# A change to a kernel

A Trainium2 kernel in Tile for eight cores. Each change is traced through the code before it is run; then its result is given, and at the end why.

## The inputs

From the reference program:

~~~python
D_MODEL = 1024
BATCH = 1
SEQ = 2048
DEPTH = 1
CHUNK = 64
D_MIX = D_MODEL
LRU_WIDTH = D_MIX // 2
LRU_HEADS = 8
LRU_HEAD_DIM = LRU_WIDTH // LRU_HEADS
CONV_WIDTH = 4
LRU_C = 8.0
POOL_WIDTH = D_MIX - LRU_WIDTH
POOL_WINDOWS = (2, 4, 8, 16)
POOL_GROUPS = len(POOL_WINDOWS)
POOL_GROUP_DIM = POOL_WIDTH // POOL_GROUPS
D_IN = 2 * LRU_WIDTH + POOL_WIDTH
D_FF = ((8 * D_MODEL // 3 + 255) // 256) * 256
EPS = 1e-6
kernel_name = "hybrid_rglru_multiscale_pool_swiglu"
_first_inputs = setup_float32
_narrow_inputs = setup_float32
~~~

The reference program's inputs, by name, type and shape, before any split over the cores:

~~~text
x: bfloat16 [1, 2048, 1024]
norm_mix_g: bfloat16 [1, 1024]
w_in: bfloat16 [1, 1024, 1536]
conv_w: bfloat16 [1, 4, 512]
conv_b: bfloat16 [1, 512]
gate_a_w: bfloat16 [1, 8, 64, 64]
gate_a_b: bfloat16 [1, 512]
gate_x_w: bfloat16 [1, 8, 64, 64]
gate_x_b: bfloat16 [1, 512]
lru_lambda: bfloat16 [1, 512]
pool_w: bfloat16 [1, 4, 128, 128]
pool_b: bfloat16 [1, 512]
pool_scale: bfloat16 [1, 512]
norm_lru_g: bfloat16 [1, 512]
norm_pool_g: bfloat16 [1, 512]
w_out: bfloat16 [1, 1024, 1024]
norm_ffn_g: bfloat16 [1, 1024]
ffn_w1: bfloat16 [1, 1024, 2816]
ffn_w3: bfloat16 [1, 1024, 2816]
ffn_w2: bfloat16 [1, 2816, 1024]
final_norm_g: bfloat16 [1024]
~~~

## The kernel

This version passes the check below. Lines that stand in the diff are not repeated here, as marked.

~~~python
import numpy as np
# ... lines 2 to 11 stand in the diff
HALO = 16
TH = T + HALO
D = 1024
KD = 8
FF = 2816
# ... lines 17 to 22 stand in the diff
    tab = np.zeros((8, P, NCST), np.float32)
    for pid in range(8):
        tab[pid, :, 0] = 1.0 if pid > 0 else 0.0
        pos = pid * T + np.arange(HALO)
        for g, w in enumerate(WINDOWS):
            tab[pid, :, 1 + g * 16:1 + (g + 1) * 16] = w / np.minimum(pos + 1, w)
        for t in range(4):
            for r in range(8):
                m = 1.0 if r < pid else 0.0
                c = t * 8 + r
                tab[pid, :, 65 + c] = 0.0 if r == 0 else m
# ... lines 34 to 336 stand in the diff
~~~

## The check

Each version is built for the chip and then run in the instruction-level simulator with its race detector on. The run must end, and the outputs must be finite and agree with the reference within bounds. A version can fail by a data race, a semaphore race, a deadlock, NaN or inf, wrong values, a read of memory that it has not written, or a refusal by the build. The simulator fills memory that was never written with NaN and refuses most reads of bytes that still belong to an earlier tile. Tile gives a tile its slot at its first write; tiles of one tag take their slots in the order in which the code first writes them, while other ready work may be reordered; a deadlock over slots is found when the kernel is built.

## Change 1, to the kernel above

~~~diff
--- before.py
+++ after.py
@@ -2,10 +2,14 @@
 import concourse.bass as bass
 import concourse.tile as tile
 from concourse import mybir
+from concourse.libnrt import PhysicalAddress, logical_to_physical_core_id
+from concourse.kernels.custom_comms.operand import get_peer_info
+from contextlib import ExitStack
 F32 = mybir.dt.float32
 BF16 = mybir.dt.bfloat16
 ACT = mybir.ActivationFunctionType
 ALU = mybir.AluOpType
+ENG = mybir.EngineType
 GROUPS = [list(range(8))]
 P = 128
 T = 256
@@ -17,6 +21,7 @@
 KF = 22
 WINDOWS = (2, 4, 8, 16)
 NCST = 1 + 64 + 96
+NSEND = 8
 def input_shard_spec():
     return {}
 def _table():
@@ -34,303 +39,442 @@
                 tab[pid, :, 97 + c] = 0.0 if r == 0 else 1.0 - m
                 tab[pid, :, 129 + c] = m
     return tab
+def _route(arm):
+    base = arm.logical - arm.logical % 8
+    ph = logical_to_physical_core_id(base, arm.node_id_4, trn_type="TRN2")
+    dst = PhysicalAddress.from_phys(ph, node_id=arm.pa.node_id)
+    peer = get_peer_info(arm.pa, dst)
+    assert dst.rid == arm.pa.rid
+    engines = [e for e in range(16) if peer.peer_dma_mask >> e & 1][:NSEND]
+    assert len(engines) == NSEND
+    return arm.logical % 8, peer.peer_pid, peer.peer_routing_id, sum(1 << e for e in engines)
+def _send(tc, cc, sems, dst, src):
+    for arm in tc.SwitchCoreId([ENG.Pool], n=512):
+        rank, pnc, rid, mask = _route(arm)
+        if rank:
+            cc.remote_dma(dst[:, rank, :], src, remote_sem=sems[rank // 4], pid=pnc, routing_id=rid, dma_engine_mask=mask)
+        else:
+            cc.wait_inc(sems[0], 3 * NSEND, acquire=[dst[:, 1:4, :]])
+            cc.wait_inc(sems[1], 4 * NSEND, acquire=[dst[:, 4:8, :]])
 def kernel(tc, ins, outs):
+    with ExitStack() as st:
+        _kernel(tc, ins, outs, st)
+def _kernel(tc, ins, outs, st):
     nc = tc.nc
+    V, A, PE, G = nc.vector, nc.scalar, nc.tensor, nc.gpsimd
     out = outs[0]
     x = ins["x"]
     pid = nc.sync.partition_id()
     ident_d = nc.inline_tensor(np.eye(P, dtype=np.float32), name="ident_tab")
     tab_d = nc.inline_tensor(_table(), name="core_tab")
-    from contextlib import ExitStack
-    with ExitStack() as st:
-        wpool = st.enter_context(tc.sbuf_pool(name="wpool", bufs=1))
-        cpool = st.enter_context(tc.sbuf_pool(name="cpool", bufs=1))
-        early = ExitStack()
-        lp = early.enter_context(tc.sbuf_pool(name="lp", bufs=1))
-        ps = st.enter_context(tc.psum_pool(name="ps", bufs=4))
-        acc_p = st.enter_context(tc.psum_pool(name="accp", bufs=1))
-        def mm(shape, dt=F32, name="mm"):
-            return ps.tile(shape, dt, name=name, tag="mm")
-        xt = [cpool.tile([P, D], BF16, name=f"xt{t}") for t in range(2)]
-        xh = cpool.tile([HALO, D], BF16, name="xh")
-        xf = x[0]
+    wpool = st.enter_context(tc.sbuf_pool(name="wpool", bufs=1))
+    cpool = st.enter_context(tc.sbuf_pool(name="cpool", bufs=1))
+    early = ExitStack()
+    lp = early.enter_context(tc.sbuf_pool(name="lp", bufs=1))
+    ps = st.enter_context(tc.psum_pool(name="ps", bufs=4))
+    acc_p = st.enter_context(tc.psum_pool(name="accp", bufs=1))
+    st.enter_context(tc.manual_schedule(engines={ENG.PE, ENG.Activation, ENG.DVE}))
+    def mm(shape, dt=F32, name="mm"):
+        return ps.tile(shape, dt, name=name, tag="mm")
+    def ac(i, shape, dt=F32, name="ac"):
+        return acc_p.tile(shape, dt, name=f"{name}_{i}", tag=f"acc{i}")
+    xt = [cpool.tile([P, D], BF16, name=f"xt{t}") for t in range(2)]
+    xh = cpool.tile([HALO, D], BF16, name="xh")
+    xf = x[0]
+    for t in range(2):
+        nc.sync.dma_start(out=xt[t][:], in_=xf[bass.ds(pid * T + t * P, P), :])
+    hoff = (pid + 7) % 8 * T + (T - HALO)
+    nc.sync.dma_start(out=xh[:], in_=xf[bass.ds(hoff, HALO), :])
+    cst = cpool.tile([P, NCST], F32, name="cst")
+    nc.sync.dma_start(out=cst[:], in_=tab_d[bass.ds(pid, 1), :, :].rearrange("o p c -> (o p) c"))
+    ident_f = cpool.tile([P, P], F32, name="ident_f")
+    A.dma_start(out=ident_f[:], in_=ident_d[:, :])
+    prm = [cpool.tile([40, P], BF16, name="prm0"), cpool.tile([24, P], BF16, name="prm1")]
+    where = {}
+    def param(i, r0, nm, n, eng):
+        src = ins[nm][0]
+        src = src.flatten() if len(src.shape) > 1 else src
+        eng.dma_start(out=prm[i][r0:r0 + n, :], in_=src.rearrange("(n c) -> n c", c=P))
+        where[nm] = (i, r0)
+        return r0 + n
+    r0 = 0
+    for nm, n in (("norm_mix_g", 8), ("conv_w", 16), ("conv_b", 4), ("gate_a_b", 4), ("gate_x_b", 4), ("lru_lambda", 4)):
+        r0 = param(0, r0, nm, n, A)
+    ga = cpool.tile([P, 4, P], BF16, name="ga")
+    gx = cpool.tile([P, 4, P], BF16, name="gx")
+    V.memset(ga[:], 0.0)
+    V.memset(gx[:], 0.0)
+    for gt, nm in ((ga, "gate_a_w"), (gx, "gate_x_w")):
+        src = ins[nm][0].rearrange("(t e) i j -> e i t j", e=2)
+        for e in range(2):
+            G.dma_start(out=gt[e * 64:(e + 1) * 64, :, e * 64:(e + 1) * 64], in_=src[e])
+    r0 = 0
+    for nm, n in (("pool_b", 4), ("pool_scale", 4), ("norm_pool_g", 4), ("norm_lru_g", 4), ("norm_ffn_g", 8)):
+        r0 = param(1, r0, nm, n, G)
+    pw = cpool.tile([P, 4, P], BF16, name="pw")
+    G.dma_start(out=pw[:], in_=ins["pool_w"][0].rearrange("g c d -> c g d"))
+    w_in = [lp.tile([P, KD, 512], BF16, name=f"w_in{b}") for b in range(3)]
+    def load_w_in(b, k0, k1):
+        nc.sync.dma_start(out=w_in[b][:, k0:k1, :],
+                          in_=ins["w_in"][0][k0 * P:k1 * P, b * 512:(b + 1) * 512].rearrange("(k p) c -> p k c", p=P))
+    load_w_in(0, 0, 4)
+    load_w_in(0, 4, 8)
+    load_w_in(2, 0, 8)
+    load_w_in(1, 0, 8)
+    w_out = wpool.tile([P, 8, D], BF16, name="w_out")
+    for b in (1, 0):
+        nc.sync.dma_start(out=w_out[:, b * 4:b * 4 + 4, :],
+                          in_=ins["w_out"][0][b * 512:(b + 1) * 512, :].rearrange("(k p) c -> p k c", p=P))
+    fcol = [0, 256, 768, 1280, 1792, 2304, 2816]
+    w13 = []
+    for i in range(6):
+        a, b = fcol[i], fcol[i + 1]
+        t13 = wpool.tile([P, 2, KD, b - a], BF16, name=f"w13_{i}")
+        for j, nm in enumerate(("ffn_w1", "ffn_w3")):
+            nc.sync.dma_start(out=t13[:, j], in_=ins[nm][0][:, a:b].rearrange("(k p) c -> p k c", p=P))
+        w13.append(t13)
+    gfin = cpool.tile([P, D], BF16, name="gfin")
+    nc.sync.dma_start(out=gfin[:], in_=ins["final_norm_g"][None, :].broadcast_to([P, D]))
+    warm = cpool.tile([P, 512], BF16, name="warm")
+    V.memset(warm[:], 0.0)
+    eps = cpool.tile([P, 1], F32, name="eps")
+    V.memset(eps[:], 1e-6)
+    ones = cpool.tile([P, 1], BF16, name="ones")
+    V.memset(ones[:], 1.0)
+    zeros = cpool.tile([P, T], F32, name="zeros")
+    V.memset(zeros[:], 0.0)
+    ssx = cpool.tile([P, 8], F32, name="ssx")
+    V.memset(ssx[:], 1.0)
+    junk = cpool.tile([P, 1], F32, name="junk")
+    A.activation(junk[:], eps[:], ACT.Sqrt)
+    wps = mm([P, 512], F32, "warm_ps")
+    for i in range(12):
+        PE.matmul(wps[:], lhsT=warm[:, 0:P], rhs=warm[:], start=True, stop=True)
+    ident = cpool.tile([P, P], BF16, name="ident")
+    V.tensor_copy(ident[:], ident_f[:])
+    sqa = cpool.tile([P, D], BF16, name="sqa")
+    sqv = cpool.tile([P, D], BF16, name="sqv")
+    rsx = cpool.tile([P, 3], F32, name="rsx")
+    dg = [cpool.tile([P, P], BF16, name=f"dg{t}") for t in range(2)]
+    dgh = cpool.tile([HALO, HALO], BF16, name="dgh")
+    H = 512
+    pc = [cpool.tile([P, 40], F32, name="pc0"), cpool.tile([P, 24], F32, name="pc1")]
+    def params_t(i):
+        n = (40, 24)[i]
+        pp_ = mm([P, n], BF16, f"prm_ps{i}")
+        PE.transpose(pp_[:], prm[i][:], ident[:n, :n])
+        V.tensor_copy(pc[i][:], pp_[:])
+    def col(nm, j):
+        i, r = where[nm]
+        return pc[i][:, r + j:r + j + 1]
+    def cols(nm, n):
+        i, r = where[nm]
+        return pc[i][:, r:r + n]
+    def halves(t):
+        A.activation(sqa[:, 0:H], xt[t][:, 0:H], ACT.Square, accum_out=ssx[:, 2 * t:2 * t + 1])
+        V.scalar_tensor_tensor(sqv[:, 0:H], xt[t][:, H:], 1.0, xt[t][:, H:], ALU.mult, ALU.mult,
+                               accum_out=ssx[:, 2 * t + 1:2 * t + 2])
+    def rstd_diag(t):
+        V.tensor_tensor(ssx[:, 2 * t:2 * t + 1], ssx[:, 2 * t:2 * t + 1], ssx[:, 2 * t + 1:2 * t + 2], ALU.add)
+        A.activation(rsx[:, t:t + 1], ssx[:, 2 * t:2 * t + 1], ACT.Sqrt, bias=eps[:], scale=1.0 / D)
+        V.reciprocal(rsx[:, t:t + 1], rsx[:, t:t + 1])
+        V.tensor_scalar(dg[t][:], ident[:], rsx[:, t:t + 1], None, ALU.mult)
+    hT = lp.tile([P, KD, TH], BF16, name="hT")
+    def spread(src, diag, dst, gain, i0):
+        n = diag.shape[-1]
+        tps = [ac(i0 + j, [P, 4, n], F32, "tp") for j in range(2)]
+        for k in range(KD):
+            PE.matmul(tps[k // 4][:, k % 4, :], lhsT=src[:, k * P:(k + 1) * P], rhs=diag, start=True, stop=True)
+        V.tensor_tensor(dst[:, 0:4, :], tps[0][:], cols(gain, 4).unsqueeze(2).broadcast_to([P, 4, n]), ALU.mult)
+        for k in range(4, 8):
+            A.activation(dst[:, k, :], tps[1][:, k - 4, :], ACT.Copy, scale=col(gain, k))
+    halves(0)
+    halves(1)
+    rstd_diag(0)
+    params_t(0)
+    spread(xt[0][:], dg[0][:], hT[:, :, HALO:HALO + P], "norm_mix_g", 0)
+    rstd_diag(1)
+    A.activation(sqa[:HALO, :], xh[:], ACT.Square, accum_out=ssx[:HALO, 4:5])
+    A.activation(rsx[:, 2:3], ssx[:, 4:5], ACT.Sqrt, bias=eps[:], scale=1.0 / D)
+    spread(xt[1][:], dg[1][:], hT[:, :, HALO + P:], "norm_mix_g", 2)
+    V.reciprocal(rsx[:, 2:3], rsx[:, 2:3])
+    V.tensor_tensor(rsx[:, 2:3], rsx[:, 2:3], cst[:, 0:1], ALU.mult)
+    V.tensor_scalar(dgh[:], ident[:HALO, :HALO], rsx[:HALO, 2:3], None, ALU.mult)
+    tph = mm([P, KD, HALO], F32, "tph")
+    for k in range(KD):
+        PE.matmul(tph[:, k, :], lhsT=xh[:, k * P:(k + 1) * P], rhs=dgh[:], start=True, stop=True)
+    V.tensor_tensor(hT[:, :, 0:HALO], tph[:], cols("norm_mix_g", 8).unsqueeze(2).broadcast_to([P, KD, HALO]), ALU.mult)
+    cdiag = lp.tile([P, 4, 4, P], BF16, name="cdiag")
+    cw = cols("conv_w", 16).rearrange("p (k m) -> p m k", k=4)
+    for m in range(4):
+        G.tensor_tensor(cdiag[:, m], ident[:].unsqueeze(1).broadcast_to([P, 4, P]),
+                        cw[:, m, :].unsqueeze(2).broadcast_to([P, 4, P]), ALU.mult)
+    sp = cpool.tile([P, 4], F32, name="sp")
+    lamn = cpool.tile([P, 4], F32, name="lamn")
+    nab = cpool.tile([P, 4], F32, name="nab")
+    ee = cpool.tile([P, 4], F32, name="ee")
+    psp = cpool.tile([P, 4], F32, name="psp")
+    hb = cpool.tile([P, 8], F32, name="hb")
+    def derived0():
+        V.tensor_scalar(lamn[:], cols("lru_lambda", 4), -1.0, None, ALU.mult)
+        V.tensor_tensor(nab[:], lamn[:], cols("lru_lambda", 4), ALU.min)
+        A.activation(ee[:], nab[:], ACT.Exp)
+        A.activation(sp[:], ee[:], ACT.Ln, bias=1.0)
+        V.scalar_tensor_tensor(sp[:], lamn[:], 0.0, sp[:], ALU.max, ALU.add)
+        V.tensor_scalar(psp[:], sp[:], 4.0, None, ALU.mult)
+        V.tensor_scalar(hb[:], cols("gate_a_b", 8), 0.5, None, ALU.mult)
+        A.activation(junk[:], eps[:], ACT.Tanh)
+    ul = lp.tile([P, 4, TH], BF16, name="ul")
+    xc = lp.tile([P, 4, T], BF16, name="xc")
+    th = lp.tile([P, 4, 2, T], F32, name="th")
+    zz = lp.tile([P, 4, T], F32, name="zz")
+    aa = lp.tile([P, 4, T], F32, name="aa")
+    qq = lp.tile([P, 4, T], F32, name="qq")
+    gl = lp.tile([P, 4, T], BF16, name="gl")
+    up = lp.tile([P, 4, TH], BF16, name="up")
+    yp = lp.tile([P, 4, T], BF16, name="yp")
+    y2 = lp.tile([P, 8, T], BF16, name="y2")
+    yl = lp.tile([P, 4, T], BF16, name="yl")
+    yg = lp.tile([P, 8, T], BF16, name="yg")
+    xch = lp.tile([P, 8], F32, name="xch")
+    xall = lp.tile([P, 8, 8], F32, name="xall")
+    pbs = cpool.tile([P, 4], F32, name="pbs")
+    cps = {}
+    def u_mm(b, m, lo=0, ks=range(KD)):
+        if (b, m) not in cps:
+            cps[b, m] = mm([P, TH], F32, f"u{b}{m}")
+        u = cps[b, m]
+        for k in ks:
+            PE.matmul(u[:, lo:], lhsT=w_in[b][:, k, m * P:(m + 1) * P], rhs=hT[:, k, lo:],
+                      start=(k == 0), stop=(k == KD - 1))
+    def evac_u(m):
+        if m < 3:
+            A.copy(ul[:, m, :], cps[0, m][:])
+        else:
+            V.tensor_copy(ul[:, m, :], cps[0, m][:])
+    def conv(m):
+        cv = mm([P, T], F32, "cv")
+        for k in range(4):
+            PE.matmul(cv[:], lhsT=cdiag[:, m, k, :], rhs=ul[:, m, HALO - 3 + k:HALO - 3 + k + T],
+                      start=(k == 0), stop=(k == 3))
+        V.tensor_scalar(xc[:, m, :], cv[:], col("conv_b", m), None, ALU.add)
+    def gates(m):
+        gr = ac(m, [P, 2, T], F32, "gr")
+        PE.matmul(gr[:, 0, :], lhsT=ga[:, m, :], rhs=xc[:, m, :], start=True, stop=True)
+        PE.matmul(gr[:, 1, :], lhsT=gx[:, m, :], rhs=xc[:, m, :], start=True, stop=True)
+        cps["g", m] = gr
+    def acts(m):
+        gr = cps["g", m]
+        A.activation(th[:, m, 0, :], gr[:, 0, :], ACT.Tanh, bias=hb[:, m:m + 1], scale=0.5)
+        V.tensor_scalar(zz[:, m, :], th[:, m, 0, :], 1.0, psp[:, m:m + 1], ALU.add, ALU.mult)
+        A.activation(th[:, m, 1, :], gr[:, 1, :], ACT.Tanh, bias=hb[:, 4 + m:5 + m], scale=0.5)
+        A.activation(aa[:, m, :], zz[:, m, :], ACT.Exp, scale=-1.0)
+        A.activation(zz[:, m, :], zz[:, m, :], ACT.Tanh)
+        A.activation(qq[:, m, :], aa[:, m, :], ACT.Square)
+        V.scalar_tensor_tensor(xc[:, m, :], th[:, m, 1, :], 1.0, xc[:, m, :], ALU.add, ALU.mult)
+        V.scalar_tensor_tensor(qq[:, m, :], qq[:, m, :], 1.0, zz[:, m, :], ALU.add, ALU.mult)
+    def cumprod(m):
+        V.tensor_tensor_scan(th[:, m, 0, :], aa[:, m, :], zeros[:], 1.0, ALU.mult, ALU.add)
+    def scan(m):
+        V.scalar_tensor_tensor(qq[:, m, :], qq[:, m, :], 0.5e-6, xc[:, m, :], ALU.max, ALU.mult)
+        V.tensor_tensor_scan(th[:, m, 1, :], aa[:, m, :], qq[:, m, :], 0.0, ALU.mult, ALU.add)
+    def pool_evac(g):
+        A.copy(up[:, g, :], cps[2, g][:])
+    def pool_tree(g):
+        cur = up[:, g, :]
+        sh = 1
+        for lev in range(g + 1):
+            nxt = lp.tile([P, TH], BF16, name=f"s{g}_{lev}", tag="spool", bufs=2)
+            lo = 2 * sh - 1
+            V.tensor_tensor(nxt[:, lo:], cur[:, lo:], cur[:, lo - sh:TH - sh], ALU.add)
+            cur = nxt[:]
+            sh *= 2
+        V.tensor_tensor(cur[:, HALO:2 * HALO], cur[:, HALO:2 * HALO], cst[:, 1 + g * 16:17 + g * 16], ALU.mult)
+        pl = lp.tile([P, T], BF16, name="pl", bufs=4)
+        V.scalar_tensor_tensor(pl[:], cur[:, HALO:], 1.0 / WINDOWS[g], up[:, g, HALO:], ALU.mult, ALU.subtract)
+        cps["pl", g] = pl
+    def pool_mm(g):
+        pp_ = mm([P, T], F32, "pp")
+        PE.matmul(pp_[:], lhsT=pw[:, g, :], rhs=cps["pl", g][:], start=True, stop=True)
+        cps["pp", g] = pp_
+    def pool_out(g):
+        A.activation(yp[:, g, :], cps["pp", g][:], ACT.Identity, bias=pbs[:, g:g + 1], scale=col("pool_scale", g))
+        A.activation(y2[:, 4 + g, :], yp[:, g, :], ACT.Square)
+        V.tensor_scalar(yg[:, 4 + g, :], yp[:, g, :], col("norm_pool_g", g), None, ALU.mult)
+    u_mm(0, 0)
+    evac_u(0)
+    derived0()
+    u_mm(0, 1)
+    evac_u(1)
+    conv(0)
+    u_mm(0, 2)
+    evac_u(2)
+    gates(0)
+    conv(1)
+    acts(0)
+    u_mm(0, 3)
+    evac_u(3)
+    gates(1)
+    conv(2)
+    acts(1)
+    params_t(1)
+    V.tensor_tensor(pbs[:], cols("pool_b", 4), cols("pool_scale", 4), ALU.mult)
+    u_mm(2, 0, ks=range(4))
+    gates(2)
+    conv(3)
+    acts(2)
+    u_mm(2, 0, ks=range(4, 8))
+    gates(3)
+    cumprod(0)
+    cumprod(1)
+    acts(3)
+    u_mm(2, 1)
+    pool_evac(0)
+    A.activation(qq[:, 0:2, :], qq[:, 0:2, :], ACT.Sqrt, scale=0.25)
+    A.activation(qq[:, 2:4, :], qq[:, 2:4, :], ACT.Sqrt, scale=0.25)
+    u_mm(2, 2)
+    u_mm(2, 3)
+    pool_evac(1)
+    cumprod(2)
+    cumprod(3)
+    for m in range(4):
+        scan(m)
+    V.tensor_copy(xch[:, 0:4], th[:, :, 0, T - 1])
+    V.tensor_copy(xch[:, 4:8], th[:, :, 1, T - 1])
+    with tc.collective(replica_groups=GROUPS, shared_outs=[xall[:]], sems=1) as cc:
+        (recv,) = cc.sems
+        inc = cc.remote_dma_broadcast_einops(xall[:], xch[:], remote_sem=recv, repeat="R p f -> S p R f")
+        cc.wait_inc(recv, inc, acquire=[xall[:]])
+    pool_evac(2)
+    pool_evac(3)
+    A.activation(junk[:], eps[:], ACT.Gelu_apprx_tanh)
+    for m in range(4):
+        u_mm(1, m, HALO)
+        A.activation(gl[:, m, :], cps[1, m][:, HALO:], ACT.Gelu_apprx_tanh)
+    for g in range(4):
+        pool_tree(g)
+        pool_mm(g)
+        pool_out(g)
+    A.activation(junk[:], eps[:], ACT.Sqrt)
+    for m in range(4):
+        V.tensor_tensor(th[:, m, 0, :], th[:, m, 0, :], gl[:, m, :], ALU.mult)
+        V.tensor_tensor(th[:, m, 1, :], th[:, m, 1, :], gl[:, m, :], ALU.mult)
+    hp = lp.tile([P, 2, D], F32, name="hp")
+    hr = cpool.tile([P, 2, D], BF16, name="hr")
+    rsb = {b: cpool.tile([P, 2], F32, name=f"rsb{b}") for b in (0, 4)}
+    def stats(base):
+        stt = mm([P, 2], F32, "stt")
         for t in range(2):
-            nc.sync.dma_start(out=xt[t][:], in_=xf[bass.ds(pid * T + t * P, P), :])
-        hoff = (pid + 7) % 8 * T + (T - HALO)
-        nc.sync.dma_start(out=xh[:], in_=xf[bass.ds(hoff, HALO), :])
-        prm = cpool.tile([64, P], BF16, name="prm")
-        rows = {}
-        r0 = 0
-        for nm, n in (("conv_w", 16), ("conv_b", 4), ("gate_a_b", 4), ("gate_x_b", 4), ("lru_lambda", 4),
-                      ("pool_b", 4), ("pool_scale", 4), ("norm_lru_g", 4), ("norm_pool_g", 4),
-                      ("norm_mix_g", 8), ("norm_ffn_g", 8)):
-            src = ins[nm][0]
-            src = src.flatten() if len(src.shape) > 1 else src
-            nc.gpsimd.dma_start(out=prm[r0:r0 + n, :], in_=src.rearrange("(n c) -> n c", c=P))
-            rows[nm] = r0
-            r0 += n
-        ident_f = cpool.tile([P, P], F32, name="ident_f")
-        nc.scalar.dma_start(out=ident_f[:], in_=ident_d[:, :])
-        cst = cpool.tile([P, NCST], F32, name="cst")
-        nc.sync.dma_start(out=cst[:], in_=tab_d[bass.ds(pid, 1), :, :].rearrange("o p c -> (o p) c"))
-        w_in = [lp.tile([P, KD, 512], BF16, name=f"w_in{b}") for b in range(3)]
-        for b in (0, 2, 1):
-            nc.sync.dma_start(out=w_in[b][:], in_=ins["w_in"][0][:, b * 512:(b + 1) * 512].rearrange("(k p) c -> p k c", p=P))
-        ga = cpool.tile([P, 4, P], BF16, name="ga")
-        gx = cpool.tile([P, 4, P], BF16, name="gx")
-        nc.gpsimd.memset(ga[:], 0.0)
-        nc.gpsimd.memset(gx[:], 0.0)
-        for gt, nm in ((ga, "gate_a_w"), (gx, "gate_x_w")):
-            src = ins[nm][0].rearrange("(t e) i j -> e i t j", e=2)
-            for e in range(2):
-                nc.scalar.dma_start(out=gt[e * 64:(e + 1) * 64, :, e * 64:(e + 1) * 64], in_=src[e])
-        pw = cpool.tile([P, 4, P], BF16, name="pw")
-        nc.scalar.dma_start(out=pw[:], in_=ins["pool_w"][0].rearrange("g c d -> c g d"))
-        w_out = wpool.tile([P, 8, D], BF16, name="w_out")
-        nc.sync.dma_start(out=w_out[:], in_=ins["w_out"][0].rearrange("(k p) c -> p k c", p=P))
-        fcol = [0, 256, 768, 1280, 1792, 2304, 2816]
-        w1 = []
-        w3 = []
-        for i in range(6):
-            a, b = fcol[i], fcol[i + 1]
-            t1 = wpool.tile([P, KD, b - a], BF16, name=f"w1_{i}")
-            t3 = wpool.tile([P, KD, b - a], BF16, name=f"w3_{i}")
-            nc.sync.dma_start(out=t1[:], in_=ins["ffn_w1"][0][:, a:b].rearrange("(k p) c -> p k c", p=P))
-            nc.sync.dma_start(out=t3[:], in_=ins["ffn_w3"][0][:, a:b].rearrange("(k p) c -> p k c", p=P))
-            w1.append(t1)
-            w3.append(t3)
-        gfin = cpool.tile([P, D], BF16, name="gfin")
-        nc.sync.dma_start(out=gfin[:], in_=ins["final_norm_g"][None, :].broadcast_to([P, D]))
-        ident = cpool.tile([P, P], BF16, name="ident")
-        nc.vector.tensor_copy(ident[:], ident_f[:])
-        eps = cpool.tile([P, 1], F32, name="eps")
-        nc.vector.memset(eps[:], 1e-6)
-        ones = cpool.tile([P, 1], BF16, name="ones")
-        nc.vector.memset(ones[:], 1.0)
-        zeros = cpool.tile([P, T], F32, name="zeros")
-        nc.vector.memset(zeros[:], 0.0)
-        q25 = cpool.tile([P, 1], F32, name="q25")
-        nc.vector.memset(q25[:], 0.25)
-        ssx = cpool.tile([P, 3], F32, name="ssx")
-        nc.vector.memset(ssx[:], 1.0)
-        sq = cpool.tile([P, D], BF16, name="sqj")
+            for k in range(4):
+                PE.matmul(stt[:, t:t + 1], lhsT=y2[:, base + k, t * P:(t + 1) * P], rhs=ones[:],
+                          start=(k == 0), stop=(k == 3))
+        A.activation(rsb[base][:], stt[:], ACT.Sqrt, bias=eps[:], scale=1.0 / 512)
+        V.reciprocal(rsb[base][:], rsb[base][:])
+    def wout_mm(base, t, acc):
+        for k in range(4):
+            for h in range(2):
+                PE.matmul(acc[h][:], lhsT=yg[:, base + k, t * P:(t + 1) * P],
+                          rhs=w_out[:, base + k, h * H:(h + 1) * H], start=(k == 0), stop=(k == 3))
+    accp = [[ac(2 * t + h, [P, H], F32, "wo") for h in range(2)] for t in range(2)]
+    stats(4)
+    for t in range(2):
+        wout_mm(4, t, accp[t])
+        for h in range(2):
+            V.scalar_tensor_tensor(hp[:, t, h * H:(h + 1) * H], accp[t][h][:], rsb[4][:, t:t + 1],
+                                   xt[t][:, h * H:(h + 1) * H], ALU.mult, ALU.add)
+    ca = lp.tile([P, 4, 8], F32, name="ca")
+    ch = lp.tile([P, 4, 8], F32, name="ch")
+    cs = lp.tile([P, 4, 8], F32, name="cs")
+    v = lambda a: a.rearrange("p (t r) -> p t r", t=4)
+    f = lambda a: a[:].rearrange("p t r -> p (t r)")
+    V.tensor_tensor(ca[:], xall[:, :, 0:4].rearrange("p r t -> p t r"), v(cst[:, 65:97]), ALU.mult)
+    V.tensor_tensor(ca[:], ca[:], v(cst[:, 97:129]), ALU.add)
+    V.tensor_tensor(ch[:], xall[:, :, 4:8].rearrange("p r t -> p t r"), v(cst[:, 129:161]), ALU.mult)
+    V.tensor_tensor_scan(f(cs), f(ca), f(ch), 0.0, ALU.mult, ALU.add)
+    for m in range(4):
+        V.scalar_tensor_tensor(yl[:, m, :], th[:, m, 0, :], cs[:, m, 7:8], th[:, m, 1, :], ALU.mult, ALU.add)
+        A.activation(y2[:, m, :], yl[:, m, :], ACT.Square)
+        V.tensor_scalar(yg[:, m, :], yl[:, m, :], col("norm_lru_g", m), None, ALU.mult)
+    ssf = cpool.tile([P, 4], F32, name="ssf")
+    rsf = cpool.tile([P, 2], F32, name="rsf")
+    h2T = cpool.tile([P, KD, T], BF16, name="h2T")
+    accl = [[mm([P, H], F32, "wl") for h in range(2)] for t in range(1)]
+    wout_mm(0, 0, accl[0])
+    stats(0)
+    accl.append([ac(2 + h, [P, H], F32, "wl") for h in range(2)])
+    wout_mm(0, 1, accl[1])
+    def h_res(t):
+        for h in range(2):
+            s = slice(h * H, (h + 1) * H)
+            V.scalar_tensor_tensor(hr[:, t, s], accl[t][h][:], rsb[0][:, t:t + 1], hp[:, t, s], ALU.mult, ALU.add)
+            A.activation(sqa[:, s], hr[:, t, s], ACT.Square, accum_out=ssf[:, 2 * t + h:2 * t + h + 1])
+    def f_diag(t):
+        V.tensor_tensor(ssf[:, 2 * t:2 * t + 1], ssf[:, 2 * t:2 * t + 1], ssf[:, 2 * t + 1:2 * t + 2], ALU.add)
+        A.activation(rsf[:, t:t + 1], ssf[:, 2 * t:2 * t + 1], ACT.Sqrt, bias=eps[:], scale=1.0 / D)
+        V.reciprocal(rsf[:, t:t + 1], rsf[:, t:t + 1])
+        V.tensor_scalar(dg[t][:], ident[:], rsf[:, t:t + 1], None, ALU.mult)
+    h_res(0)
+    f_diag(0)
+    spread(hr[:, 0], dg[0][:], h2T[:, :, 0:P], "norm_ffn_g", 0)
+    h_res(1)
+    f_diag(1)
+    early.close()
+    late = st.enter_context(tc.sbuf_pool(name="late", bufs=1, reuse_waits="tile"))
+    w2 = []
+    for i in range(2):
+        t2 = late.tile([P, 11, D], BF16, name=f"w2_{i}")
+        nc.sync.dma_start(out=t2[:], in_=ins["ffn_w2"][0][i * 1408:(i + 1) * 1408, :].rearrange("(k p) c -> p k c", p=P))
+        w2.append(t2)
+    ff = late.tile([P, KF, T], BF16, name="ff")
+    NSPLIT = 3
+    gu = {}
+    def ffn_mm(m, c0, c1):
+        ci = max(i for i in range(6) if fcol[i] <= m * P)
+        o = m * P - fcol[ci]
+        if m not in gu:
+            gu[m] = mm([P, 2, T], F32, "gu")
+        for j in range(2):
+            for k in range(KD):
+                PE.matmul(gu[m][:, j, c0:c1], lhsT=w13[ci][:, j, k, o:o + P], rhs=h2T[:, k, c0:c1],
+                          start=(k == 0), stop=(k == KD - 1))
+    def ffn_ev(m):
+        sg = late.tile([P, T], F32, name="sg", bufs=2)
+        A.activation(sg[:], gu[m][:, 0, :], ACT.Silu)
+        V.tensor_tensor(ff[:, m, :], sg[:], gu[m][:, 1, :], ALU.mult)
+    for m in range(NSPLIT):
+        ffn_mm(m, 0, P)
+    spread(hr[:, 1], dg[1][:], h2T[:, :, P:T], "norm_ffn_g", 2)
+    A.activation(junk[:], eps[:], ACT.Silu)
+    for m in range(NSPLIT):
+        ffn_mm(m, P, T)
+        ffn_ev(m)
+    for m in range(NSPLIT, KF):
+        ffn_mm(m, 0, T)
+        ffn_ev(m)
+    A.activation(junk[:], eps[:], ACT.Sqrt)
+    ssg = cpool.tile([P, 2, 2], F32, name="ssg")
+    rsg = cpool.tile([P, 2], F32, name="rsg")
+    oall = [w13[1 + t][:].rearrange("p a k c -> p (a k c)").rearrange("p (r f) -> p r f", r=8) for t in range(2)]
+    orow = out[0].rearrange("(r t p) f -> t p r f", r=8, t=2)
+    with tc.collective(replica_groups=GROUPS, shared_outs=oall, sems=4) as cc:
         for t in range(2):
-            nc.scalar.activation(sq[:], xt[t][:], ACT.Square, accum_out=ssx[:, t:t + 1])
-        nc.scalar.activation(sq[:HALO, :], xh[:], ACT.Square, accum_out=ssx[:HALO, 2:3])
-        rsx = cpool.tile([P, 3], F32, name="rsx")
-        nc.scalar.activation(rsx[:], ssx[:], ACT.Sqrt, bias=eps[:], scale=1.0 / D)
-        nc.vector.reciprocal(rsx[:], rsx[:])
-        nc.vector.tensor_tensor(rsx[:, 2:3], rsx[:, 2:3], cst[:, 0:1], ALU.mult)
-        prm_ps = mm([P, 64], BF16, "prm_ps")
-        nc.tensor.transpose(prm_ps[:], prm[:], ident[:64, :64])
-        pc = cpool.tile([P, 64], F32, name="pc")
-        nc.vector.tensor_copy(pc[:], prm_ps[:])
-        def col(nm, i):
-            return pc[:, rows[nm] + i:rows[nm] + i + 1]
-        def cols(nm, n):
-            return pc[:, rows[nm]:rows[nm] + n]
-        hT = lp.tile([P, KD, TH], BF16, name="hT")
-        for t in (0, 1):
-            xn = lp.tile([P, D], BF16, name="xn", tag="xn", bufs=2)
-            nc.vector.tensor_scalar(xn[:], xt[t][:], rsx[:, t:t + 1], None, ALU.mult)
-            tp = mm([P, KD, P], BF16, "tp")
-            for k in range(KD):
-                nc.tensor.transpose(tp[:, k, :], xn[:, k * P:(k + 1) * P], ident[:])
-            nc.vector.tensor_tensor(hT[:, :, HALO + t * P:HALO + (t + 1) * P], tp[:],
-                                    cols("norm_mix_g", 8).unsqueeze(2).broadcast_to([P, KD, P]), ALU.mult)
-        xnh = lp.tile([HALO, D], BF16, name="xnh", tag="xn", bufs=2)
-        nc.vector.tensor_scalar(xnh[:], xh[:], rsx[:HALO, 2:3], None, ALU.mult)
-        tph = mm([P, KD, HALO], BF16, "tph")
-        for k in range(KD):
-            nc.tensor.transpose(tph[:, k, :], xnh[:, k * P:(k + 1) * P], ident[:HALO, :HALO])
-        nc.vector.tensor_tensor(hT[:, :, 0:HALO], tph[:],
-                                cols("norm_mix_g", 8).unsqueeze(2).broadcast_to([P, KD, HALO]), ALU.mult)
-        sp = cpool.tile([P, 4], F32, name="sp")
-        lamn = cpool.tile([P, 4], F32, name="lamn")
-        nc.vector.tensor_scalar(lamn[:], cols("lru_lambda", 4), -1.0, None, ALU.mult)
-        nab = cpool.tile([P, 4], F32, name="nab")
-        nc.vector.tensor_tensor(nab[:], lamn[:], cols("lru_lambda", 4), ALU.min)
-        ee = cpool.tile([P, 4], F32, name="ee")
-        nc.scalar.activation(ee[:], nab[:], ACT.Exp)
-        nc.scalar.activation(sp[:], ee[:], ACT.Ln, bias=1.0)
-        nc.vector.scalar_tensor_tensor(sp[:], lamn[:], 0.0, sp[:], ALU.max, ALU.add)
-        psp = cpool.tile([P, 4], F32, name="psp")
-        nsp = cpool.tile([P, 4], F32, name="nsp")
-        nc.vector.tensor_scalar(psp[:], sp[:], 4.0, None, ALU.mult)
-        nc.vector.tensor_scalar(nsp[:], sp[:], -4.0, None, ALU.mult)
-        hb = cpool.tile([P, 8], F32, name="hb")
-        nc.vector.tensor_scalar(hb[:], pc[:, rows["gate_a_b"]:rows["gate_a_b"] + 8], 0.5, None, ALU.mult)
-        pbs = cpool.tile([P, 4], F32, name="pbs")
-        nc.vector.tensor_tensor(pbs[:], cols("pool_b", 4), cols("pool_scale", 4), ALU.mult)
-        cdiag = lp.tile([P, 16, P], BF16, name="cdiag")
-        for j in range(16):
-            nc.vector.tensor_scalar(cdiag[:, j, :], ident[:], col("conv_w", j), None, ALU.mult)
-        def u_tile(b, m, lo):
-            u = mm([P, TH], F32, "u")
-            for k in range(KD):
-                nc.tensor.matmul(u[:, lo:], lhsT=w_in[b][:, k, m * P:(m + 1) * P], rhs=hT[:, k, lo:],
-                                 start=(k == 0), stop=(k == KD - 1))
-            return u
-        ul = lp.tile([P, 4, TH], BF16, name="ul")
-        xc = lp.tile([P, 4, T], BF16, name="xc")
-        tr = lp.tile([P, 4, T], F32, name="tr")
-        ti = lp.tile([P, 4, T], BF16, name="ti")
-        aa = lp.tile([P, 4, T], F32, name="aa")
-        qq = lp.tile([P, 4, T], F32, name="qq")
-        ix = ti
-        bb = qq
-        hl = lp.tile([P, 4, T], F32, name="hl")
-        gl = lp.tile([P, 4, T], BF16, name="gl")
-        sr = lp.tile([P, 4], F32, name="sr")
-        xch = lp.tile([P, 8], F32, name="xch")
-        for m in range(4):
-            u = u_tile(0, m, 0)
-            nc.scalar.copy(ul[:, m, :], u[:])
-            cv = mm([P, T], F32, "cv")
-            for k in range(4):
-                nc.tensor.matmul(cv[:], lhsT=cdiag[:, k * 4 + m, :], rhs=ul[:, m, HALO - 3 + k:HALO - 3 + k + T],
-                                 start=(k == 0), stop=(k == 3))
-            nc.vector.tensor_scalar(xc[:, m, :], cv[:], col("conv_b", m), None, ALU.add)
-            gr = mm([P, 2, T], F32, "gr")
-            nc.tensor.matmul(gr[:, 0, :], lhsT=ga[:, m, :], rhs=xc[:, m, :], start=True, stop=True)
-            nc.tensor.matmul(gr[:, 1, :], lhsT=gx[:, m, :], rhs=xc[:, m, :], start=True, stop=True)
-            nc.scalar.activation(tr[:, m, :], gr[:, 0, :], ACT.Tanh, bias=hb[:, m:m + 1], scale=0.5,
-                                 accum_out=sr[:, m:m + 1])
-            nc.scalar.activation(ti[:, m, :], gr[:, 1, :], ACT.Tanh, bias=hb[:, 4 + m:5 + m], scale=0.5)
-            nc.scalar.activation(aa[:, m, :], tr[:, m, :], ACT.Exp, bias=nsp[:, m:m + 1], scale=nsp[:, m:m + 1])
-            nc.scalar.activation(tr[:, m, :], tr[:, m, :], ACT.Tanh, bias=psp[:, m:m + 1], scale=psp[:, m:m + 1])
-            nc.scalar.activation(qq[:, m, :], aa[:, m, :], ACT.Square)
-            nc.vector.scalar_tensor_tensor(ix[:, m, :], ti[:, m, :], 1.0, xc[:, m, :], ALU.add, ALU.mult)
-            nc.vector.scalar_tensor_tensor(qq[:, m, :], qq[:, m, :], 1.0, tr[:, m, :], ALU.add, ALU.mult)
-        nc.vector.scalar_tensor_tensor(sr[:], sr[:], float(T), nsp[:], ALU.add, ALU.mult)
-        nc.scalar.activation(xch[:, 0:4], sr[:], ACT.Exp)
-        nc.scalar.activation(bb[:], qq[:], ACT.Sqrt, scale=0.25)
-        for m in range(4):
-            nc.vector.scalar_tensor_tensor(bb[:, m, :], bb[:, m, :], 0.5e-6, ix[:, m, :], ALU.max, ALU.mult)
-            nc.vector.tensor_tensor_scan(hl[:, m, :], aa[:, m, :], bb[:, m, :], 0.0, ALU.mult, ALU.add)
-        nc.vector.tensor_copy(xch[:, 4:8], hl[:, :, T - 1])
-        xall = lp.tile([P, 8, 8], F32, name="xall")
-        with tc.collective(replica_groups=GROUPS, shared_outs=[xall[:]], sems=1) as cc:
-            (recv,) = cc.sems
-            inc = cc.remote_dma_broadcast_einops(xall[:], xch[:], remote_sem=recv, repeat="R p f -> S p R f")
-            cc.wait_inc(recv, inc, acquire=[xall[:]])
-        up = lp.tile([P, 4, TH], BF16, name="up")
-        yp = lp.tile([P, 4, T], BF16, name="yp")
-        y2 = lp.tile([P, 8, T], BF16, name="y2")
-        yg = lp.tile([P, 8, T], BF16, name="yg")
-        for g in range(4):
-            u = u_tile(2, g, 0)
-            nc.scalar.copy(up[:, g, :], u[:])
-            cur = up[:, g, :]
-            sh = 1
-            for lev in range(g + 1):
-                nxt = lp.tile([P, TH], F32, name=f"s{g}_{lev}", tag="spool", bufs=2)
-                lo = 2 * sh - 1
-                nc.vector.tensor_tensor(nxt[:, lo:], cur[:, lo:], cur[:, lo - sh:TH - sh], ALU.add)
-                cur = nxt[:]
-                sh *= 2
-            nc.vector.tensor_tensor(cur[:, HALO:2 * HALO], cur[:, HALO:2 * HALO], cst[:, 1 + g * 16:17 + g * 16], ALU.mult)
-            pl = lp.tile([P, T], BF16, name="pl", bufs=2)
-            nc.vector.scalar_tensor_tensor(pl[:], cur[:, HALO:], 1.0 / WINDOWS[g], up[:, g, HALO:], ALU.mult, ALU.subtract)
-            pp = mm([P, T], F32, "pp")
-            nc.tensor.matmul(pp[:], lhsT=pw[:, g, :], rhs=pl[:], start=True, stop=True)
-            nc.scalar.activation(yp[:, g, :], pp[:], ACT.Identity, bias=pbs[:, g:g + 1], scale=col("pool_scale", g))
-            nc.scalar.activation(y2[:, 4 + g, :], yp[:, g, :], ACT.Square)
-            nc.vector.tensor_scalar(yg[:, 4 + g, :], yp[:, g, :], col("norm_pool_g", g), None, ALU.mult)
-        for m in range(4):
-            u = u_tile(1, m, HALO)
-            nc.scalar.activation(gl[:, m, :], u[:, HALO:], ACT.Gelu_apprx_tanh)
-        hr = cpool.tile([P, 2, D], F32, name="hr")
-        def branch(base, src):
-            stt = mm([P, 2], F32, "stt")
-            for t in range(2):
-                for k in range(4):
-                    nc.tensor.matmul(stt[:, t:t + 1], lhsT=y2[:, base + k, t * P:(t + 1) * P], rhs=ones[:],
-                                     start=(k == 0), stop=(k == 3))
-            rs = cpool.tile([P, 2], F32, name=f"rs{base}")
-            nc.scalar.activation(rs[:], stt[:], ACT.Sqrt, bias=eps[:], scale=1.0 / 512)
-            nc.vector.reciprocal(rs[:], rs[:])
-            acc = [[acc_p.tile([P, 512], F32, name=f"acc{t}{h}") for h in range(2)] for t in range(2)]
-            for k in range(4):
-                for t in range(2):
-                    for h in range(2):
-                        nc.tensor.matmul(acc[t][h][:], lhsT=yg[:, base + k, t * P:(t + 1) * P],
-                                         rhs=w_out[:, base + k, h * 512:(h + 1) * 512], start=(k == 0), stop=(k == 3))
-            for t in range(2):
-                for h in range(2):
-                    nc.vector.scalar_tensor_tensor(hr[:, t, h * 512:(h + 1) * 512], acc[t][h][:], rs[:, t:t + 1],
-                                                   src(t, h), ALU.mult, ALU.add)
-        branch(4, lambda t, h: xt[t][:, h * 512:(h + 1) * 512])
-        ca = lp.tile([P, 4, 8], F32, name="ca")
-        ch = lp.tile([P, 4, 8], F32, name="ch")
-        cs = lp.tile([P, 4, 8], F32, name="cs")
-        v = lambda a: a.rearrange("p (t r) -> p t r", t=4)
-        nc.vector.tensor_tensor(ca[:], xall[:, :, 0:4].rearrange("p r t -> p t r"), v(cst[:, 65:97]), ALU.mult)
-        nc.vector.tensor_tensor(ca[:], ca[:], v(cst[:, 97:129]), ALU.add)
-        nc.vector.tensor_tensor(ch[:], xall[:, :, 4:8].rearrange("p r t -> p t r"), v(cst[:, 129:161]), ALU.mult)
-        f = lambda a: a[:].rearrange("p t r -> p (t r)")
-        nc.vector.tensor_tensor_scan(f(cs), f(ca), f(ch), 0.0, ALU.mult, ALU.add)
-        yl = lp.tile([P, 4, T], BF16, name="yl")
-        for m in range(4):
-            nc.vector.tensor_tensor_scan(hl[:, m, :], aa[:, m, :], bb[:, m, :], cs[:, m, 7:8], ALU.mult, ALU.add)
-            nc.vector.tensor_tensor(yl[:, m, :], hl[:, m, :], gl[:, m, :], ALU.mult)
-            nc.scalar.activation(y2[:, m, :], yl[:, m, :], ACT.Square)
-            nc.vector.tensor_scalar(yg[:, m, :], yl[:, m, :], col("norm_lru_g", m), None, ALU.mult)
-        branch(0, lambda t, h: hr[:, t, h * 512:(h + 1) * 512])
-        early.close()
-        late = st.enter_context(tc.sbuf_pool(name="late", bufs=1, reuse_waits="tile"))
-        w2 = []
-        for i in range(2):
-            t2 = late.tile([P, 11, D], BF16, name=f"w2_{i}")
-            nc.sync.dma_start(out=t2[:], in_=ins["ffn_w2"][0][i * 1408:(i + 1) * 1408, :].rearrange("(k p) c -> p k c", p=P))
-            w2.append(t2)
-        ssf = cpool.tile([P, 2], F32, name="ssf")
-        rsf = cpool.tile([P, 2], F32, name="rsf")
-        h2T = late.tile([P, KD, T], BF16, name="h2T")
-        for t in range(2):
-            nc.scalar.activation(sq[:], hr[:, t, :], ACT.Square, accum_out=ssf[:, t:t + 1])
-            nc.scalar.activation(rsf[:, t:t + 1], ssf[:, t:t + 1], ACT.Sqrt, bias=eps[:], scale=1.0 / D)
-            nc.vector.reciprocal(rsf[:, t:t + 1], rsf[:, t:t + 1])
-            hn = late.tile([P, D], BF16, name=f"hn{t}")
-            nc.vector.tensor_scalar(hn[:], hr[:, t, :], rsf[:, t:t + 1], None, ALU.mult)
-            tp = mm([P, KD, P], BF16, "tp2")
-            for k in range(KD):
-                nc.tensor.transpose(tp[:, k, :], hn[:, k * P:(k + 1) * P], ident[:])
-            nc.vector.tensor_tensor(h2T[:, :, t * P:(t + 1) * P], tp[:],
-                                    cols("norm_ffn_g", 8).unsqueeze(2).broadcast_to([P, KD, P]), ALU.mult)
-        ff = late.tile([P, KF, T], BF16, name="ff")
-        for m in range(KF):
-            ci = max(i for i in range(6) if fcol[i] <= m * P)
-            o = m * P - fcol[ci]
-            g = mm([P, T], F32, "g")
-            u = mm([P, T], F32, "u3")
-            for k in range(KD):
-                nc.tensor.matmul(g[:], lhsT=w1[ci][:, k, o:o + P], rhs=h2T[:, k, :], start=(k == 0), stop=(k == KD - 1))
-            for k in range(KD):
-                nc.tensor.matmul(u[:], lhsT=w3[ci][:, k, o:o + P], rhs=h2T[:, k, :], start=(k == 0), stop=(k == KD - 1))
-            sg = late.tile([P, T], F32, name="sg", bufs=2)
-            nc.scalar.activation(sg[:], g[:], ACT.Silu)
-            nc.vector.tensor_tensor(ff[:, m, :], sg[:], u[:], ALU.mult)
-        ssg = cpool.tile([P, 2, 2], F32, name="ssg")
-        rsg = cpool.tile([P, 2], F32, name="rsg")
-        for t in range(2):
-            acc = [acc_p.tile([P, 512], F32, name=f"acc{t}{h}") for h in range(2)]
-            for k in range(KF):
-                for h in range(2):
-                    nc.tensor.matmul(acc[h][:], lhsT=ff[:, k, t * P:(t + 1) * P],
-                                     rhs=w2[k // 11][:, k % 11, h * 512:(h + 1) * 512], start=(k == 0), stop=(k == KF - 1))
+            hg = late.tile([P, D], F32, name=f"hg{t}")
+            ob = late.tile([P, D], BF16, name=f"ob{t}")
             for h in range(2):
-                nc.vector.tensor_tensor(hr[:, t, h * 512:(h + 1) * 512], hr[:, t, h * 512:(h + 1) * 512], acc[h][:], ALU.add)
-                nc.scalar.activation(sq[:, h * 512:(h + 1) * 512], hr[:, t, h * 512:(h + 1) * 512], ACT.Square,
-                                     accum_out=ssg[:, t, h:h + 1])
-            nc.vector.tensor_tensor(ssg[:, t, 0:1], ssg[:, t, 0:1], ssg[:, t, 1:2], ALU.add)
-            nc.scalar.activation(rsg[:, t:t + 1], ssg[:, t, 0:1], ACT.Sqrt, bias=eps[:], scale=1.0 / D)
-            nc.vector.reciprocal(rsg[:, t:t + 1], rsg[:, t:t + 1])
-            ob = late.tile([P, D], BF16, name=f"ob{t}")
-            nc.vector.scalar_tensor_tensor(ob[:], hr[:, t, :], rsg[:, t:t + 1], gfin[:], ALU.mult, ALU.mult)
-            oall = nc.dram_tensor(f"oall{t}", [8, P, D], BF16)
-            with tc.collective(replica_groups=GROUPS, shared_outs=[oall[:, :, :]], sems=1) as cc:
-                (recv,) = cc.sems
-                inc = cc.remote_dma_broadcast_einops(oall[:, :, :], ob[:], remote_sem=recv, repeat="R p f -> S R p f")
-                cc.wait_inc(recv, inc, acquire=[oall[:, :, :]])
-            nc.sync.dma_start(out=out[0].rearrange("(r t p) f -> t r p f", r=8, t=2)[t], in_=oall[:, :, :])
+                s = slice(h * H, (h + 1) * H)
+                acc = ac(2 * t + h, [P, H], F32, "w2a")
+                PE.matmul(acc[:], lhsT=ident[:], rhs=hr[:, t, s], start=True, stop=False)
+                for k in range(KF):
+                    PE.matmul(acc[:], lhsT=ff[:, k, t * P:(t + 1) * P], rhs=w2[k // 11][:, k % 11, s],
+                              start=False, stop=(k == KF - 1))
+                A.activation(sqa[:, s], acc[:], ACT.Square, accum_out=ssg[:, t, h:h + 1])
+                V.tensor_tensor(hg[:, s], acc[:], gfin[:, s], ALU.mult)
+            V.tensor_tensor(ssg[:, t, 0:1], ssg[:, t, 0:1], ssg[:, t, 1:2], ALU.add)
+            A.activation(rsg[:, t:t + 1], ssg[:, t, 0:1], ACT.Sqrt, bias=eps[:], scale=1.0 / D)
+            V.reciprocal(rsg[:, t:t + 1], rsg[:, t:t + 1])
+            A.activation(ob[:, 0:H], hg[:, 0:H], ACT.Copy, scale=rsg[:, t:t + 1])
+            V.tensor_scalar(ob[:, H:], hg[:, H:], rsg[:, t:t + 1], None, ALU.mult)
+            _send(tc, cc, cc.sems[2 * t:2 * t + 2], oall[t], ob[:])
+            nc.sync.dma_start(out=orow[t][:, 0, :], in_=ob[:])
+            nc.scalar.dma_start(out=orow[t][:, 1:4, :], in_=oall[t][:, 1:4, :])
+            nc.sync.dma_start(out=orow[t][:, 4:8, :], in_=oall[t][:, 4:8, :])
~~~

### Trace

1. Hunks in order.
   - Imports, `ENG`, and `NSEND = 8`.
   - `_route` and `_send`: a remote DMA into core 0 only, with semaphores `sems[rank // 4]`.
   - `_kernel` is rewritten: PE, ACT and DVE run under `manual_schedule`. PSUM tags are `mm` (4 slots) and `acc0`..`acc3` (1 each).
   - Parameters split into `prm[0]` (40 rows) and `prm[1]` (24 rows). `w13` merges w1 and w3. `spread` transposes through diagonal matmuls.
   - The scan becomes a local scan plus a running product in `th`. New tiles include `zz`, `hp`, `sqv`, `warm` and `hg`; `hr` becomes BF16; `h2T` moves to `cpool`.
   - The output gather lands in `w13[1]` and `w13[2]` instead of DRAM.

2. PSUM size. `mm` takes four banks and the `acc` tags four, eight in all. The largest tiles are `[P, 2, T]`, `[P, 4, P]` and `[P, 512]` F32, each 2048 bytes. The Trainium skill's PSUM page gives 8 banks of 2 KiB, so this fits exactly.

3. Can fixed engine order and `mm` slots form a cycle? First writes run: warm_ps, prm_ps0, tph, u00, u01, cv0, u02, cv1, u03, cv2, prm_ps1, u20, cv3, u21, u22, u23, u10.
   - u01 needs warm_ps, which has no reader. cv1 needs u00, and `evac_u(0)` stands earlier.
   - cv3 needs u03, copied by `evac_u(3)`. u23 needs cv3, read inside `conv(3)`.
   - u10 needs u20, read by `pool_evac(0)`. u11..u13 need u21..u23, whose `pool_evac` calls all precede.
   - At the tail: stt4, wl0, wl1, stt0, gu0, gu1, gu2. gu1 needs stt0, read in `stats(0)`. gu2 and gu3 need the wl tiles, read by `h_res(0)` earlier.
   
   Every reader precedes the reuse, so no cycle appears.

4. The `acc` tags: `spread` uses 0,1 and then 2,3; `gates(m)` uses m; `wo` uses 0..3; `wl` for t=1 uses 2,3; the second spreads use 0,1 and 2,3; `w2a` uses 2t+h. `spread(hr[:, 1], ..., 2)` follows `h_res(1)`, which reads acc2 and acc3. This order also closes.

5. Does a split group lose partial sums? `u_mm(2, 0, ks=range(4))` leaves u20 open while gates(2) and cv3 run in other banks, so no start clears u20's bits. In `gu`, the j=0 group ends before j=1 starts. The second half's start clears bits over the bank but not data, and the finished columns are never accumulated again. No value is lost.

6. Scan algebra. `zz = (tanh + 1) * psp`, and `aa = exp(-zz)` equals the former exponent with `nsp`. `cumprod` starts at 1.0 and adds `zeros`, giving the prefix product; its last column replaces the former exp of the sum. `yl = th0 * cs + th1` after both are multiplied by `gl` equals the former carried scan times `gl`. `gates(m)` reads `xc` before `acts(m)` overwrites it. The values hold.

7. New indices.
   - Parameter rows: 8+16+4+4+4+4 = 40 and 4+4+4+4+8 = 24. `cols("gate_a_b", 8)` spans both gate biases.
   - `cdiag[:, m, k]` takes weight k*4+m through `"p (k m) -> p m k"`.
   - Pool tree: sh=1 gives lo=1; sh=2 gives lo=3 and reads from 1; sh=8 gives lo=15 and reads from 7. Each read starts at the previous lo, so no unwritten column is read.
   - `ssx` is preset to 1.0, so the rows beyond HALO in column 4 are defined.

8. Operands. `G.tensor_tensor` touches SBUF only. `V.scalar_tensor_tensor` and `V.tensor_tensor` have at most one PSUM tensor each. Matmul pairs are BF16 on both sides, including `ident` with the BF16 `hr`. These close.

9. The gather. Ranks 1..3 use `sems[0]`, matching `3 * NSEND` = 24; ranks 4..7 use `sems[1]`, matching 32. t=0 uses sems 0,1 and t=1 uses 2,3, so no wait shares increments with the other t. The increment per engine inside `remote_dma` is not printed. The landing tile has 2*8*512 = 8192 elements = 8*1024. `w13_1` serves m 2..5 and `w13_2` serves m 6..9, all read before the collective opens with `shared_outs=oall`. Other cores leave rows 1..7 unreceived in their own buffers. Which core's output is compared is not shown.

10. SBUF space grows: `hp` is 8192 bytes, `th` plus `zz` replace smaller tiles, and `h2T` is outside the late pool. Does it fit? Bytes per partition:
    - `wpool`: w_out 16384 + w13 2*8*2816*2 = 90112, giving 106496.
    - `lp`: w_in 24576, hT 4352, cdiag 4096, ul 2176, xc 2048, th 8192, zz+aa+qq 12288, gl 2048, up 2176, yp 2048, y2 4096, yl 2048, yg 4096, xch+xall 288, spool 1088, pl 2048, hp 8192, ca/ch/cs 384. The sum is 86240.
    - `cpool`: xt 4096, xh 2048, cst 644, ident_f 512, prm 512, ga/gx/pw 3072, gfin 2048, warm 1024, zeros 1024, ident 256, sqa+sqv 4096, dg 512, dgh 32, pc 256, hr 4096, h2T 4096. The sum is 28324 before small vectors.
    
    The total is at least 106496 + 86240 + 28324 = 221060.

11. All three pools are open together until `early.close()`, and `late` opens only after it. None of the w13 and w_in tiles drops out. The Trainium skill's SBUF page gives 224 KiB active and about 208 KiB usable (212992 bytes) after the DMA descriptor scratch. The total passes that by 8068 bytes, yet stays below the raw 229376.

12. Check of the method on the passing version: wpool 106496, lp about 80200 (with `ix = ti` and `bb = qq` saving space), cpool about 25000. That is about 211700, just inside the about 208 KiB, so the same count agrees with the earlier pass. The late pool (w2 45056, ff 11264, sg 2048, hg 8192, ob 4096 = 70656) would fit in lp's place, but the early phase is the larger one.

13. Ranking: slots, PSUM groups, indices and carry algebra close. The only definite disagreement is early-phase SBUF space, which would be met at build, before any run. It depends on the 16 KiB scratch being reserved in this build; without that reserve the kernel fits. The forecast is a refusal for lack of space, held with moderate confidence because the rest of the rewrite is consistent.

Verdict before the run: the build refuses it (chance of passing: 45 in 100).

### Result

The version was refused by the build.

~~~text
ValueError: Not enough space for pool "lp" with 84.21875 kb per partition, max_allocated=0 in MemoryType.SB. There was 75.59375 kb per partition left
Pool allocated at kernel.py:89
~~~

## Trying a fix

Steps 10 and 11 found it: their 86240 bytes for `lp` are the message's 84.21875 kb, against 75.59375 kb (77408 bytes) left, so 8832 bytes must go. `hp` can lie over the finished `zz` and `qq` (8192), and `sqv` needs only its first half (1024).

~~~diff
--- before.py
+++ after.py
@@ -154,5 +154,5 @@
     V.tensor_copy(ident[:], ident_f[:])
     sqa = cpool.tile([P, D], BF16, name="sqa")
-    sqv = cpool.tile([P, D], BF16, name="sqv")
+    sqv = cpool.tile([P, 512], BF16, name="sqv")
     rsx = cpool.tile([P, 3], F32, name="rsx")
     dg = [cpool.tile([P, P], BF16, name=f"dg{t}") for t in range(2)]
@@ -360,5 +360,5 @@
         V.tensor_tensor(th[:, m, 0, :], th[:, m, 0, :], gl[:, m, :], ALU.mult)
         V.tensor_tensor(th[:, m, 1, :], th[:, m, 1, :], gl[:, m, :], ALU.mult)
-    hp = lp.tile([P, 2, D], F32, name="hp")
+    hp = [a[:].rearrange("p m c -> p (m c)") for a in (zz, qq)]
     hr = cpool.tile([P, 2, D], BF16, name="hr")
     rsb = {b: cpool.tile([P, 2], F32, name=f"rsb{b}") for b in (0, 4)}
@@ -381,5 +381,5 @@
         wout_mm(4, t, accp[t])
         for h in range(2):
-            V.scalar_tensor_tensor(hp[:, t, h * H:(h + 1) * H], accp[t][h][:], rsb[4][:, t:t + 1],
+            V.scalar_tensor_tensor(hp[t][:, h * H:(h + 1) * H], accp[t][h][:], rsb[4][:, t:t + 1],
                                    xt[t][:, h * H:(h + 1) * H], ALU.mult, ALU.add)
     ca = lp.tile([P, 4, 8], F32, name="ca")
@@ -407,5 +407,5 @@
         for h in range(2):
             s = slice(h * H, (h + 1) * H)
-            V.scalar_tensor_tensor(hr[:, t, s], accl[t][h][:], rsb[0][:, t:t + 1], hp[:, t, s], ALU.mult, ALU.add)
+            V.scalar_tensor_tensor(hr[:, t, s], accl[t][h][:], rsb[0][:, t:t + 1], hp[t][:, s], ALU.mult, ALU.add)
             A.activation(sqa[:, s], hr[:, t, s], ACT.Square, accum_out=ssf[:, 2 * t + h:2 * t + h + 1])
     def f_diag(t):
~~~

`lp` falls to 78048 bytes and the room left for it rises to 78432, a margin of 384. The last uses of `zz` in `acts` and of `qq` in `scan` precede every write of `hp`, and each holds 1024 F32 values, one row of `hp`. The late pool needs 70656 bytes and fits. The remaining risk is a fault in the large rewrite that the refusal hid, since nothing of it has run yet; a pass is still the likelier outcome. Chance of passing: 77 in 100.

The patched version was refused by the build.

~~~text
ValueError: After the barrier signal I-1219 (kernel.py:459), a core can reach the end of the program without waiting for the barrier (by arm 4 of any switch_core_id). On that path, issue one of the tc.collective's transfers or signals, or call its wait_entry_barrier.
~~~

### A second try, on top of the first

The space fault is gone: the build now gets as far as a barrier check that the first refusal hid. Counting lines from the hunk header, kernel.py:459 is `with tc.collective(replica_groups=GROUPS, shared_outs=oall, sems=4) as cc:`. Its transfers stand only in `_send`, under `if rank:`. The arm whose rank is 0 takes the `else`, which has only two `cc.wait_inc` calls. Those declare counts and execute nothing by default, so that path signals the barrier and never waits for it; arm 4 is likely one with rank 0. The change set this off with its gather into one core. The repair has to supply a wait on every path. One `cc.wait_entry_barrier` over `oall`, the buffers this collective shares, does so ahead of both switches, while a call in the `else` would be issued twice.

~~~diff
--- before.py
+++ after.py
@@ -458,4 +458,5 @@
     orow = out[0].rearrange("(r t p) f -> t p r f", r=8, t=2)
     with tc.collective(replica_groups=GROUPS, shared_outs=oall, sems=4) as cc:
+        cc.wait_entry_barrier(synchronizes=oall)
         for t in range(2):
             hg = late.tile([P, D], F32, name=f"hg{t}")
~~~

Every core, rank 0 included, now waits for the barrier before either switch, and the sends of the other ranks still follow it. Each core signals without needing a transfer of this collective, so the wait closes no cycle. No tile or count changes. The risks are what `synchronizes` accepts, which no printed line shows, and a later fault in the counts of `remote_dma` or in the numerics, as nothing has run in the simulator yet. Chance of passing: 64 in 100.

The patched version passed the check.

The pass confirms that both refusals are gone: `lp` fits, and every core's path waits for the barrier. It was not run on a chip. The patch cures both faults and keeps the gather into core 0. Placed ahead of the switches, the wait stands on the sending ranks' paths too, where the check did not ask for it; what `synchronizes` holds back there is not printed. The `sqv` cut was not run alone, and what arm 4 stands for stays unshown.

## Why change 1 failed

The rule for space comes from the first message: a pool must fit in what the pools open beside it leave. The about 208 KiB usable per partition comes from the Trainium skill's SBUF page. Before the change `lp` needed about 80200 bytes. `hp` (8192) and `zz` (4096) outweigh the dropped `xn` and `ti`, while `h2T`, `sqv` and `warm` take more of `cpool` than the BF16 `hr` gives back.

The second rule comes from the second message: after a collective's barrier signal, each path to the end needs a transfer, a signal or a barrier wait of that collective. Before the change each gather was a `remote_dma_broadcast_einops` outside any switch, so every core issued a transfer.

On a chip. The build refuses this version, so no program exists and nothing reaches a chip.

The trace in hindsight. The forecast was right, by the right cause. Step 10 decided it: its `lp` sum is the message's size exactly.

Step 11's overrun of 8068 is below the real 8832 at least partly because step 10 left the small vectors and padding out and said "at least". The result settles the doubt in step 13 over the 16 KiB reserve: 106496 + 28324 + 77408 = 212228, just under the about 208 KiB.

Step 13 called the rest of the rewrite consistent and the space the only definite disagreement, which is false: a second fault stood behind the first. Step 9 counted the receives of rank 0 and did not ask how that path waits for the entry barrier. It left open the increment per engine and did not take up how peers' writes are ordered against core 0's earlier `w13` reads; the patched version passed the check with both in place.

To carry over. When a rewrite adds tiles to pools that stay open together, add up every pool open at that time in bytes, small vectors included, against the about 208 KiB usable per partition. Here the 8192 bytes of `hp` alone fall 640 short of 8832, and the 1024 bytes from `sqv` cover the rest. When transfers move into the arms of a switch, check that every path, that of an arm which only receives included, issues a transfer or a signal of the collective or waits for its barrier, inside the arm or outside the switch.
